# A change to a kernel

A Trainium2 kernel in Tile. Each change is traced through the code before it is run; then its result is given, and at the end why.

## The inputs

From the reference program:

~~~python
D_MODEL = 1024
BATCH = 1
SEQ = 256
DEPTH = 2
N_MEM = 256
EPS = 1e-6
CHUNK = 128
N_BRANCH = 4
S5_WIDTH = 512
S5_GROUP = 16
S5_GROUPS = S5_WIDTH // S5_GROUP
S5_STATE = 64
S5_DT_MIN = 1e-3
S5_DT_MAX = 1e-1
SSD_HEADS = 8
SSD_HEAD_DIM = 64
SSD_WIDTH = SSD_HEADS * SSD_HEAD_DIM
SSD_GROUPS = 2
SSD_HEADS_PER_GROUP = SSD_HEADS // SSD_GROUPS
SSD_STATE = 64
SSD_CONV = 4
SSD_CONV_DIM = SSD_WIDTH + 2 * SSD_GROUPS * SSD_STATE
RET_HEADS = 8
RET_HEAD_DIM = 64
RET_WIDTH = RET_HEADS * RET_HEAD_DIM
ROPE_BASE = 10000.0
LRU_WIDTH = 512
LRU_BLOCKS = 8
LRU_BLOCK = LRU_WIDTH // LRU_BLOCKS
LRU_CONV = 4
LRU_C = 8.0
SECTION_WIDTHS = (S5_WIDTH, SSD_WIDTH, SSD_CONV_DIM, SSD_HEADS,
                  RET_WIDTH, RET_WIDTH, RET_WIDTH, RET_WIDTH,
                  LRU_WIDTH, LRU_WIDTH, N_BRANCH * D_MODEL)
IN_TOTAL = sum(SECTION_WIDTHS)
BRANCH_WIDTH = 512
XA_HEADS = 4
XA_HEAD_DIM = D_MODEL // XA_HEADS
D_FF = 2816
N_EXPERTS = 8
TOP_K = 2
D_FF_EXPERT = 3584
~~~

The reference program's inputs, by name, type and shape:

~~~text
x: float32 [1, 256, 1024]
mem: float32 [1, 256, 1024]
positions: int32 [1, 256]
norm_mix: float32 [2, 1024]
w_in: float32 [2, 1024, 8968]
b_gate: float32 [2, 4096]
s5_lam_re: float32 [2, 32, 64]
s5_lam_im: float32 [2, 32, 64]
s5_b_re: float32 [2, 32, 64, 16]
s5_b_im: float32 [2, 32, 64, 16]
s5_c_re: float32 [2, 32, 16, 64]
s5_c_im: float32 [2, 32, 16, 64]
s5_d: float32 [2, 32, 16]
s5_log_dt: float32 [2, 32]
s5_w_glu: float32 [2, 512, 512]
ssd_conv_w: float32 [2, 4, 768]
ssd_conv_b: float32 [2, 768]
ssd_dt_bias: float32 [2, 8]
ssd_a_log: float32 [2, 8]
ssd_d: float32 [2, 8]
ssd_norm: float32 [2, 512]
ret_norm: float32 [2, 512]
lru_conv_w: float32 [2, 4, 512]
lru_conv_b: float32 [2, 512]
lru_wa: float32 [2, 8, 64, 64]
lru_ba: float32 [2, 512]
lru_wx: float32 [2, 8, 64, 64]
lru_bx: float32 [2, 512]
lru_lam: float32 [2, 512]
w_branch: float32 [2, 4, 512, 1024]
w_out: float32 [2, 1024, 1024]
norm_xa: float32 [2, 1024]
norm_mem: float32 [2, 1024]
xa_wq: float32 [2, 1024, 1024]
xa_wk: float32 [2, 1024, 1024]
xa_wv: float32 [2, 1024, 1024]
xa_wo: float32 [2, 1024, 1024]
norm_ffn: float32 [2, 1024]
ffn_w1: float32 [1, 1024, 2816]
ffn_w3: float32 [1, 1024, 2816]
ffn_w2: float32 [1, 2816, 1024]
moe_router: float32 [1, 1024, 8]
moe_w1: float32 [1, 8, 1024, 3584]
moe_w3: float32 [1, 8, 1024, 3584]
moe_w2: float32 [1, 8, 3584, 1024]
norm_final: float32 [1024]
~~~

## The kernel

This version passes the check below. Parts that the changes do not touch are left out, as marked.

~~~python
import math
from contextlib import ExitStack
from types import SimpleNamespace
import numpy as np
import concourse.bass as bass
import concourse.tile as tile
from concourse import mybir
F32 = mybir.dt.float32
F32R = mybir.dt.float32r
I32 = mybir.dt.int32
AF = mybir.ActivationFunctionType
ALU = mybir.AluOpType
AX = mybir.AxisListType
PSUM = bass.MemoryType.PSUM
P = 128
T = 256
D = 1024
EPS = 1e-6
NL = 2
MB = 33
SPARE = 3
MSP = 4
CAP = 19
RAW, WHI, WLO, LEAD = 6, 5, 4, 2
# ... lines 25 to 30 stand in the diff
C_SCW, C_SCB, C_LCW, C_LCB, C_BA, C_BX, C_LAM, C_SN, C_RN, C_SD, C_AL, C_DTB, C_S5D = (
    0, 24, 30, 46, 50, 54, 58, 62, 66, 70, 74, 82, 90)
NP = 106
N_MIX, N_XA, N_MEM, N_FFN, N_FIN = 0, 2, 4, 6, 8
K_ID, K_TI, K_TS, K_IO, K_SEL, NK = 0, 128, 256, 384, 512, 1536
def f(ap):
    return ap.bitcast(F32)
# ... lines 38 to 44 left out
class Parts:
    def __init__(self, nb):
        self.nb = nb
        self.hi, self.lo = {}, {}
        self.ready = [Event() for _ in range((nb + 3) // 4)]
    def h(self, k, s=slice(None)):
        return self.hi[k // 4][:, k % 4, s]
    def l(self, k, s=slice(None)):
        return self.lo[k // 4][:, k % 4, s]
    def hs(self, k, n):
        return self.hi[k // 4][:, k % 4:k % 4 + n, :]
    def ls(self, k, n):
        return self.lo[k // 4][:, k % 4:k % 4 + n, :]
# ... lines 58 to 60 left out
def together(gens):
    gens = [g for g in gens if g is not None]
    while gens:
        gens = [g for g in gens if next(g, 0) is None]
        if gens:
            yield
class Users:
    def __init__(self, jobs, tiles):
        self.left, self.tiles = len(jobs), tiles
        for j in jobs:
            j.uses.append(self)
class Job:
    def __init__(self, w, c0, n, kb, banks, mm, evac=None, need=None, start=None):
        self.w, self.c0, self.n, self.kb, self.banks = w, c0, n, kb, banks
        self.mm, self.evac, self.start = mm, evac, start
        self.need = need or (lambda k: ())
# ... lines 77 to 82 stand in the diff
class Engine:
    def __init__(self, eng, key, loom):
        self.eng, self.key, self.loom = eng, key, loom
    def __getattr__(self, name):
        fn = getattr(self.eng, name)
        def call(out, *a, **k):
            self.loom.charge(self.key, name, out, a, k)
            return fn(out, *a, **k)
        return call
SETS = {AF.Gelu_apprx_tanh: ("gelu",), AF.Sqrt: ("sqrt",), AF.Silu: ("silu",), AF.Sin: ("sin", "silu"), AF.Exp: ("exp",),
        AF.Tanh: ("exp", "gelu", "silu")}
class Loom:
    LANES = dict(norm=(0.2, 22.06), evac=(0.6, 1046.56), s5=(0.0, 3.12), q=(0.4, 3.12), a=(0.2, 2.0), b=(0.2, 3.12))
    BUSY = 5.5
    def __init__(self):
        self.clk = dict(pe=0.0, dve=0.0, act=0.0, pool=0.0, dma=0.0)
        self.lanes = {n: dict(q=[], cur=None, wait=(), ready=0.0) for n in self.LANES}
        self.now = 0.0
        self.t0 = self.end = 0.0
        self.set = self.last = None
        self.side = 4
        self.tiles = self.want = 0
        self.signals = []
        self.acc = []
    def charge(self, key, name, out, a, k):
        n = out.free_size()
        ins = [x for x in a if isinstance(x, bass.AP)]
# ... lines 110 to 115 stand in the diff
            if s and self.set not in s:
                self.set = s[0]
                c += 1.28
        elif key == "pool":
            c = 0.25 + n * (0.0022 if name == "tensor_tensor" else 0.0009 if name == "memset" else 0.0035)
        elif key == "dma":
            self.clk["dma"] = max(self.clk["dma"], self.now) + out.partition_size() * out.free_nbytes() / 360e3
            self.end = max(self.end, self.clk["dma"] + 2.0)
            return
        else:
            n = max([n] + [x.free_size() for x in ins[:1]])
            fast = name in ("tensor_scalar", "tensor_copy") and not psum
            c = 0.07 + n * (0.0063 if name == "reciprocal" else 0.00052 if fast else 0.00104) + 0.06 * psum
            if any(x.tensor.name == self.last for x in ins):
                c += 0.13
            self.last = out.tensor.name
# ... lines 132 to 134 left out
    def spawn(self, lane, gen):
        e = Event()
        self.lanes[lane]["q"].append((gen, e))
        return e
    def signal(self, e):
        self.signals.append(e)
    def stage(self, ln):
        gen, e = ln["cur"]
        self.t0 = self.end = max(ln["ready"], 0.0)
        self.signals = []
        try:
            y = next(gen)
# ... lines 147 to 152 left out
        ln["ready"], ln["wait"] = end, ()
# ... lines 154 to 159 left out
    def pump(self):
        again = True
        while again:
            again = False
            for rank, (n, (early, queue)) in enumerate(self.LANES.items()):
                ln = self.lanes[n]
                while True:
# ... lines 167 to 170 left out
                    if any(w.t is None for w in ln["wait"]):
                        break
                    if ln["wait"]:
                        ln["ready"] = max([ln["ready"]] + [w.t for w in ln["wait"]])
# ... lines 175 to 177 left out
                    if ln["ready"] > self.now + early or max(self.clk["dve"], self.clk["act"]) > self.now + queue:
                        break
                    self.stage(ln)
                    self.now = max(self.now, self.clk["pe"])
                    again = True
    def until(self, cond):
        self.pump()
        n = 0
        while not cond():
            self.now += 0.25
            self.pump()
            n += 1
            assert n < 4000, f"the order waits for itself at {self.now:.0f}: {[(x, v['cur'] and v['cur'][0].__name__, len(v['wait'])) for x, v in self.lanes.items()]}, {self.tiles} tiles, {self.side} banks"
    def wait(self, events):
        self.until(lambda: all(e.t is not None and e.t <= self.now + 0.1 for e in events))
    def banks(self, n):
        while self.side < n:
            yield
        self.side -= n
    def drain(self):
        self.until(lambda: all(v["cur"] is None and not v["q"] for v in self.lanes.values()))
class Stream:
    def __init__(self, k, items):
        self.k, self.items = k, items
        self.flat = [(j, c) for j in items if isinstance(j, Job) for c in j.chunks()]
# ... lines 203 to 216 stand in the diff
                t = k.m("rawm")
            t = t[:, :nk * j.n]
            k.loom.clk["dma"] = max(k.loom.clk["dma"], k.loom.now) + nk * j.n * 1.43e-3
            k.nc.sync.eng.dma_start(t.rearrange("p (k n) -> p k n", k=nk), src.rearrange("(k p) n -> p k n", p=P))
            self.loaded.append((t, k.loom.clk["dma"] + 2.0, own))
    def high(self):
        k, lm = self.k, self.k.loom
        t, at, _ = self.loaded[len(self.his)]
        hi = k.wh.tile([P, 1024], F32R, tag="whi", name=k.name("whi"))[:, :t.shape[1]]
        lm.t0 = lm.end = max(at, lm.now)
        k.nc.scalar.activation(hi, t, AF.Copy)
        self.his.append((hi, lm.end + 0.1))
# ... lines 229 to 235 stand in the diff
        self.his[i] = None
# ... lines 237 to 248 stand in the diff
        while len(self.ready) <= min(i + self.lead, len(self.flat) - 1):
            n = len(self.ready)
            at = self.loaded[n][1]
            if at > lm.now:
                if n > i:
                    break
                lm.until(lambda: lm.now >= at)
            self.split(n)
            self.load()
    def run(self):
        k, lm = self.k, self.k.loom
        i = 0
        for it in self.items:
            if not isinstance(it, Job):
                it()
                lm.pump()
                continue
            if it.start:
                it.start()
            it.begin.t = lm.now
            acc = None
            for k0, nk in it.chunks():
                self.ahead(i)
                lm.pump()
                if acc is None:
                    while sum(b for b, _ in lm.acc) + it.banks > 4:
                        lm.wait([lm.acc.pop(0)[1]])
                    acc = [k.acc_bank() for _ in range(it.banks)]
                hi, lo, at = self.ready[i]
# ... lines 278 to 287 stand in the diff
                    k.free(u.tiles)
            if it.evac:
                self.emit(it, acc)
            else:
                it.out.t = lm.now
    def emit(self, it, acc):
        lm = self.k.loom
        end = Event()
        end.t = lm.now + 0.2
        def gen():
            yield end
            yield from self.k.room(it.room)
            r = it.evac(acc)
            if r is not None:
                yield from r
            lm.signal(it.out)
        lm.acc.append((it.banks, lm.spawn("evac", gen())))
class Trunk:
    def __init__(self, ctx, tc, a):
        self.tc, self.a = tc, a
        self.loom = Loom()
        raw = tc.nc
        self.raw = raw
        self.nc = SimpleNamespace(**{n: Engine(getattr(raw, n), key, self.loom) for n, key in (
            ("tensor", "pe"), ("vector", "dve"), ("scalar", "act"), ("gpsimd", "pool"), ("sync", "dma"))})
        pool = lambda nm, bufs, **kw: ctx.enter_context(tc.tile_pool(name=nm, bufs=bufs, **kw))
        self.cst = pool("cst", 1)
        self.sm = pool("sm", 2)
        self.accp, self.sidep = pool("acc", 4, space=PSUM), pool("side", 4, space=PSUM)
        self.mp = pool("m", MB)
        self.wr, self.wh, self.wl = pool("wr", RAW), pool("wh", WHI), pool("wl", WLO)
        self.n = 0
        self.has = {n: Event() for n in ("decay", "rope", "bias", "s5")}
    def name(self, s):
        self.n += 1
        return f"{s}_{self.n}"
    def acc_bank(self):
        return self.accp.tile([P, 512], F32, tag="acc", name=self.name("acc"))
    def bank(self):
        yield from self.loom.banks(1)
        return self.sidep.tile([P, 512], F32, tag="side", name=self.name("ps"))
    def warm(self, n):
        ps = yield from self.bank()
        for _ in range(n):
            self.nc.tensor.matmul(ps[:, :P], self.ident, self.ident, start=True, stop=True)
        self.drop()
    def two_banks(self):
        yield from self.loom.banks(2)
        return [self.sidep.tile([P, 512], F32, tag="side", name=self.name("ps")) for _ in range(2)]
    def drop(self, n=1):
        self.loom.side += n
    def m(self, what, dt=F32):
        self.loom.tiles += 1
        assert self.loom.tiles <= MB, f"no tile is left for {what} at {self.loom.now:.0f}"
        return self.mp.tile([P, 1024], dt, tag="m", name=self.name(what))
    def free(self, n=1):
        self.loom.tiles -= n
    def room(self, n):
        self.loom.want += n
        while self.loom.tiles + n > MB:
            yield
        self.loom.want -= n
    def m4(self, what, dt=F32):
        return self.m(what, dt).rearrange("p (b t) -> p b t", b=4)
    def alloc(self, x, i, what):
        x.hi[i], x.lo[i] = self.m4(what + "h", F32R), self.m4(what + "l", F32R)
    def small(self, n, tag, dt=F32, bufs=None):
        return self.sm.tile([P, n], dt, tag=tag, name=self.name(tag), **({"bufs": bufs} if bufs else {}))
# ... lines 356 to 376 left out
        self.scr, self.used = self.m("scr"), 0
# ... lines 378 to 407 left out
        for _ in range(3):
# ... lines 409 to 482 left out
    def sincos(self, out, x, n, eng):
# ... lines 484 to 491 left out
        x2 = x[:, None, :].to_broadcast([P, 2, n])
        eng.tensor_scalar(r, k, -c1, None, op0=ALU.mult)
        eng.tensor_tensor(v(r), v(r), x2, op=ALU.add)
# ... lines 495 to 523 left out
    def derive_s5(self):
# ... lines 525 to 527 left out
        self.used = 0
        v = lambda t: t.rearrange("p (l n) -> p l n", l=NL)
        g = lambda nm: c.tile([P, n2], F32, name=nm)
        step, th, mag, lrs = (self.scratch(n2) for _ in range(4))
        lr, li = (v(self.lam[:, i * n2:i * n2 + n2]) for i in range(2))
        yield from self.exp_acc(step, self.lam[:, 2 * n2:], n2, eng)
        eng.tensor_tensor(v(lrs), lr, v(step), op=ALU.mult)
        eng.tensor_tensor(v(th), li, v(step), op=ALU.mult)
# ... lines 536 to 584 left out
        self.used = 0
# ... lines 586 to 599 left out
        ct, st = self.rope = [c.tile([P, 2, 64], F32, name=f"rope{i}") for i in range(2)]
# ... lines 601 to 604 left out
    def split(self, hi, lo, src, scale=None):
        nc = self.nc
        if scale is None:
            nc.scalar.activation(hi, src, AF.Copy)
            yield
            nc.vector.tensor_tensor(lo, src, f(hi), op=ALU.subtract)
        else:
            nc.scalar.activation(hi, src, AF.Copy, scale=scale)
            yield
            nc.vector.scalar_tensor_tensor(lo, src, scale, f(hi), op0=ALU.mult, op1=ALU.subtract)
    def mm3(self, out, xh, xl, wh, wl, start, stop):
        mm = self.nc.tensor.matmul
        mm(out, xh, wh, start=start, stop=False)
        mm(out, xh, wl, start=False, stop=False)
        mm(out, xl, wh, start=False, stop=stop)
    def lin_tm(self, w, n0, n1, x, kb, ev, extra=None, after=(), free=0):
        jobs = []
        for nb, c0 in enumerate(range(n0, n1, 512)):
            n = min(512, n1 - c0)
            def mm(acc, k, wh, wl, nb=nb, n=n):
                for t in range(2):
                    s = slice(t * P, t * P + P)
                    self.mm3(acc[t][:, :n], x.h(k, s), x.l(k, s), wh, wl, k == 0, k == kb - 1 and extra is None)
                    if k == kb - 1 and extra is not None:
                        extra(nb, acc[t][:, :n])
# ... lines 630 to 636 left out
    def lin_fm(self, w, n0, n1, x, kb, ev, free=0):
        jobs = []
        for c0 in range(n0, n1, 512):
            n = min(512, n1 - c0)
            bs = (n + P - 1) // P
            def mm(acc, k, wh, wl, n=n, bs=bs):
                for b in range(bs):
                    m = min(P, n - b * P)
                    o = slice(b * P, b * P + m)
                    out = acc[b // 2][:m, b % 2 * T:b % 2 * T + T]
                    for i, (ww, xx) in enumerate(((wh, x.h(k)), (wh, x.l(k)), (wl, x.h(k)))):
                        self.nc.tensor.matmul(out, ww[:, o], xx, start=(k == 0 and b % 2 == 0 and i == 0),
                                              stop=(k == kb - 1 and i == 2), skip_group_check=True)
# ... lines 650 to 657 left out
    def norm(self, wi, src, events, x, keep=None):
# ... lines 659 to 686 left out
    def to_fm(self, n, x, nb=8, scale=None, b0=0, what="x"):
# ... lines 688 to 707 left out
    def s5_tables(self, l):
# ... lines 709 to 724 left out
        while k < 64:
# ... lines 726 to 728 left out
            if 2 * k < 64:
                nk = [self.small(16, f"ek{i}")[:, :, None] for i in range(2)]
# ... lines 731 to 735 left out
    def s5_ops(self, l, q):
# ... lines 737 to 740 left out
        B = z1[:, 0:256].rearrange("p (i b h) -> p i b h", i=4, b=4)
# ... lines 742 to 783 left out
        C0 = tc_[:, 512:768].rearrange("p (i b h) -> p i b h", i=2, b=4)
# ... lines 785 to 805 left out
        ps = (yield from self.bank()).rearrange("p (b n) -> p b n", b=4)
# ... lines 807 to 824 left out
    def s5(self, l, U, ready, ys):
        ops, tb = [None] * 4, []
        built, done = [Event() for _ in range(4)], [Event() for _ in range(4)]
# ... lines 828 to 848 left out
    def s5_quarter(self, l, q, tb, ops, U, ys):
# ... lines 850 to 873 left out
        a_, b_ = slice(0, 63), slice(1, 64)
# ... lines 875 to 893 left out
    def s5_in(self, U):
        nc = self.nc
        def ev(b0, ps, n):
            if not U:
                U.append(self.m("s5u").rearrange("p (a c) -> p a c", a=16))
            Uv = U[0].rearrange("p (q b) c -> p q b c", b=4)
            for q in range(4):
                for j in range(4):
                    src = ps[32 * q:32 * q + 32, :, j::4]
                    dst = Uv[32 * (3 - j):32 * (3 - j) + 32, q, b0:b0 + 2, :]
                    nc.scalar.copy(dst, src)
        return ev
    def s5_glu(self, l, ys, yout):
# ... lines 907 to 915 left out
        def ev(b0, ps, n):
            if not b0:
                self.alloc(yout, 0, "y5")
            tg = self.m("s5tg")[:, 0:512].rearrange("p (b t) -> p b t", b=2)
            nc.scalar.activation(tg, ps, AF.Tanh, scale=0.5)
            yield
            nc.vector.scalar_tensor_tensor(tg, tg, 1.0, ys[0][:, b0:b0 + 2, :], op0=ALU.add, op1=ALU.mult)
            yield from self.split(yout.hs(b0, 2), yout.ls(b0, 2), tg, scale=0.5)
            self.free()
            if b0:
                self.free()
                self.loom.signal(yout.ready[0])
# ... lines 928 to 1006 left out
    def ssd(self, l, w_in, x, yout):
        nc = self.nc
        mm = nc.tensor.matmul
        s = {}
        def ev(b0, ps, n):
            if b0 == 6:
                df = self.m("dtf")[:8, :T]
                nc.vector.tensor_copy(df, ps[:8, 0, :])
                yield
                for t in range(2):
                    nc.tensor.transpose(ps[:, 1, 8 * t:8 * t + 8], df[:, t * P:t * P + P], self.ident[:8, :8])
                self.free()
                yield
                s["dt"] = self.small(16, "ddt", bufs=1)
                nc.vector.tensor_copy(s["dt"], ps[:, 1, :16])
                return
            if b0 == 0:
                s["x"] = self.m4("ds")
            if b0 == 4:
                s["bc"] = self.m("dbc").rearrange("p (b t) -> p b t", b=4)
            xc = s["x"][:, b0:b0 + 2, :] if b0 < 4 else s["bc"][:, 0:2, :]
            yield from self.conv(xc, ps, b0, l, C_SCW, C_SCB)
            yield
            if b0 < 4:
                th = self.m("dth")[:, 0:512].rearrange("p (b t) -> p b t", b=2)
            else:
                th = s["bc"][:, 2:4, :]
            nc.scalar.activation(th, xc, AF.Tanh, scale=0.5)
            yield
            nc.vector.scalar_tensor_tensor(xc, th, 1.0, xc, op0=ALU.add, op1=ALU.mult)
            if b0 < 4:
                self.free()
# ... lines 1039 to 1105 left out
        def task():
# ... lines 1107 to 1125 left out
            for b0 in range(0, 4, 2):
                py = (yield from self.bank()).rearrange("p (b t) -> p b t", b=2)
                for b in range(2):
                    for i in range(2):
# ... lines 1130 to 1132 left out
                        kw = dict(skip_group_check=True)
# ... lines 1134 to 1150 left out
            for t in range(2):
                for b in range(4):
                    mm(pq[:, t:t + 1], zt[:, b, t * P:t * P + P], self.ones, start=(b == 0), stop=(b == 3))
            self.free()
            yield from self.room(2)
            self.alloc(yout, 0, "yd")
            for b in range(4):
                yield from self.split(yout.h(b), yout.l(b), y[:, b, :], scale=self.hn[:, l, b:b + 1])
# ... lines 1159 to 1161 left out
            self.drop()
            self.rs = self.small(2, "drs")
            self.rsqrt2(self.rs, ss)
            self.loom.signal(yout.ready[0])
        return jx, jz, task
    def ret(self, l, w_in, x, yout):
        nc = self.nc
        mm = nc.tensor.matmul
        hv = lambda ap: ap.rearrange("p (h e) -> p h e", h=8)
        s = {}
        def evr(w):
            def ev(nb, t, ps, n):
                ct, st = self.rope
                if not t:
                    s["a" + w] = self.m(f"ra{w}").rearrange("p (t n) -> p t n", t=2)
                A = s["a" + w][:, t, :]
                src = hv(ps)
                B = self.m("rb")[:, 0:512]
                nc.vector.tensor_tensor(hv(A), src, ct[:, t, None, :].to_broadcast([P, 8, 64]), op=ALU.mult)
                for hf in range(2):
# ... lines 1182 to 1188 stand in the diff
            if not t:
                s["v"] = self.m("rv").rearrange("p (t n) -> p t n", t=2)
            nc.scalar.copy(s["v"][:, t, :], ps)
        def evg(nb, t, ps, n):
            if not t:
                s["g"] = self.m("rsg").rearrange("p (t n) -> p t n", t=2)
            sg = s["g"][:, t, :]
# ... lines 1196 to 1201 left out
        def to_heads(w):
            A = s["a" + w]
            yield from self.room(1)
            fm = s[w] = self.m4(f"rf{w}")
            for b0 in range(0, 4, 2):
                ps = (yield from self.bank()).rearrange("p (b t) -> p b t", b=2)
                for b in range(2):
                    for t in range(2):
                        nc.tensor.transpose(ps[:, b, t * P:t * P + P], A[:, t, (b0 + b) * P:(b0 + b) * P + P],
                                            self.ident)
                yield
                nc.scalar.copy(fm[:, b0:b0 + 2, :], ps)
                self.drop()
            self.free()
            yield
        def scores():
            yield from self.room(5)
            dtab = [self.m4("rdt") for _ in range(2)]
# ... lines 1220 to 1304 left out
    def gate(self, l, br, x, w_in):
# ... lines 1306 to 1310 left out
        def ev(nb, t, ps, n):
            if t not in tg:
                tg[t] = self.m("tg")
            nc.scalar.activation(tg[t][:, nb * 512:nb * 512 + 512], ps, AF.Tanh, scale=0.5)
        c0 = SEC["gate"] + br * D
        return tg, self.lin_tm(w_in, c0, c0 + D, x, 8, ev, extra=bias, after=(self.has["bias"],))
    def branch(self, l, br, y, tg, merged, first):
        nc = self.nc
        done = []
        def ev(nb, t, ps, n):
            if t not in merged:
                merged[t] = self.m("merged")
            o = slice(nb * 512, nb * 512 + 512)
            g, m = tg[t][:, o], merged[t][:, o]
            one = br == first[nb] and br != 1
            nc.vector.scalar_tensor_tensor(m if one else g, g, 1.0, ps, op0=ALU.add, op1=ALU.mult)
            if one:
                pass
            elif br == first[nb]:
                nc.vector.tensor_scalar(m, g, self.rs[:, t:t + 1], None, op0=ALU.mult)
            elif br != 1:
                nc.vector.tensor_tensor(m, m, g, op=ALU.add)
            else:
                nc.vector.scalar_tensor_tensor(m, g, self.rs[:, t:t + 1], m, op0=ALU.mult, op1=ALU.add)
            done.append(t)
            if len(done) == 4:
                self.free(2)
# ... lines 1338 to 1340 left out
        self.nc.vector.tensor_tensor(h, h, ps, op=ALU.add)
    def mixing(self, l, events, order):
        a, lm = self.a, self.loom
        w_in = a["w_in"][l]
        x = Parts(8)
        yl, yd, yr, y5 = (Parts(4) for _ in range(4))
# ... lines 1347 to 1355 left out
        first = [min(range(4), key=lambda br: order.index(f"{l}b{br}{h}")) for h in "ab"]
# ... lines 1357 to 1365 left out
        jobs = dict(x=jx, gl=jgl, bc=jb[:1], dt=jb[1:], u=ju, q=jq, k=jk, z=jz, v=jv, g=jg)
# ... lines 1367 to 1376 left out
        jobs.update(glu=glu, outa=out[:1], outb=out[1:], norm=spawn("norm", self.norm(N_MIX + l, self.h_tiles(), events, x)),
                    lru=spawn("a", lru()), ssd=spawn("b", ssd()), ret=spawn("a", ret()), build=spawn("s5", build),
                    run=spawn("q", run) + spawn("q", glu_task()), merge=spawn("norm", merge()))
        return {f"{l}{n}": j for n, j in jobs.items()}, [j.out for j in out]
    def mem_jobs(self, l):
        nc = self.nc
        x = [Parts(8), Parts(8)] if l else [Parts(8)] * 2
        kk, vv = {}, {}
# ... lines 1385 to 1406 left out
    def cross(self, l, events, jk, jv, k, v):
        nc, a, lm = self.nc, self.a, self.loom
        mm = nc.tensor.matmul
# ... lines 1410 to 1476 left out
        jobs = dict(xq0=jq[:1], xq1=jq[1:], xo0=wo[:1], xo1=wo[1:], xa=[lambda: lm.spawn("a", task())],
                    xnorm=[lambda: lm.spawn("norm", self.norm(N_XA + l, self.h_tiles(), events, x))])
        return {f"{l}{n}": j for n, j in jobs.items()}, [j.out for j in wo]
    def ffn(self, l, x):
        nc, a, lm = self.nc, self.a, self.loom
        w1, w3, w2 = (a[f"ffn_w{i}"][0] for i in (1, 3, 2))
        hid = Parts(FF // P)
        items, jobs = [], []
        for c0 in range(0, FF, 512):
            w = min(512, FF - c0)
            s = {}
            def ev1(nb, t, ps, n, s=s):
                if not t:
                    s["h"] = self.m("ht").rearrange("p (t n) -> p t n", t=2)
                nc.scalar.activation(s["h"][:, t, :n], ps, AF.Silu)
            def ev3(nb, t, ps, n, s=s):
                ht = s["h"][:, t, :n]
                nc.vector.tensor_tensor(ht, ht, ps, op=ALU.mult)
# ... lines 1495 to 1505 left out
    def moe(self, l, events):
        nc, a, lm = self.nc, self.a, self.loom
        mm = nc.tensor.matmul
        st = SimpleNamespace()
        x = Parts(8)
        st.routed, st.weighted, st.scaled, st.placed = (Event() for _ in range(4))
        st.parts = Event(), Event()
# ... lines 1513 to 1553 left out
        def ev(acc):
            lf = self.m("lf")
            nc.scalar.copy(lf[:NE, :T], acc[0][:NE, 0:T])
            yield
            for t in range(2):
                nc.tensor.transpose(acc[0][:, T + t * NE:T + t * NE + NE], lf[:NE, t * P:t * P + P], self.ident[:NE, :NE])
            self.free()
            yield from self.warm(W3)
            yield
            st.lg = self.small(2 * NE, "lg", bufs=1)
            nc.vector.tensor_copy(st.lg, acc[0][:, T:T + 2 * NE])
        job = Job(a["moe_router"], 0, NE, 8, 1, logits, ev, need=lambda k: (x.ready[k // 4],))
        job.room = 1
        Users([job], 4)
        def route():
# ... lines 1569 to 1572 left out
            sel, comb, slot = (mp.tile([P, 2, NE], F32, name=n) for n in ("sel2", "comb", "slot"))
# ... lines 1574 to 1604 left out
            nc.vector.tensor_tensor(comb, comb, mx[:, :, None].to_broadcast([P, 2, NE]), op=ALU.mult)
            lm.signal(st.weighted)
            yield 20.0
            ps = yield from self.bank()
            nc.tensor.transpose(ps[:2 * NE, 0:P], slot.rearrange("p t e -> p (t e)"), self.ident)
            yield
            m1, m2 = self.small(1, "m1", bufs=1), self.small(1, "m2", bufs=1)
            nc.vector.tensor_reduce(m1[:2 * NE], ps[:2 * NE, 0:P], axis=AX.X, op=ALU.max)
            yield
            nc.tensor.transpose(ps[:1, P:P + 2 * NE], m1[:2 * NE], self.ident[:2 * NE, :2 * NE])
            yield
            st.most = mp.tile([P, 1], I32, name="most")
            nc.vector.tensor_reduce(m2[:1], ps[:1, P:P + 2 * NE], axis=AX.X, op=ALU.max)
            nc.vector.tensor_copy(st.most[:1], m2[:1])
            self.drop()
# ... lines 1620 to 1624 left out
        return keep(), [before], [after, job], st
    def experts(self, st):
        nc, a, lm = self.nc, self.a, self.loom
        mm = nc.tensor.matmul
        nb = FE // 512
        b_ = SimpleNamespace()
        gathered = [[Event(), Event()] for _ in range(NE)]
# ... lines 1632 to 1644 stand in the diff
        def gather(es):
# ... lines 1646 to 1652 stand in the diff
            for t in range(2):
                for i, e in enumerate(es):
                    nc.vector.tensor_scalar(G[:, i, t, :], self.iota, st.slot[:, t, e:e + 1], None, op0=ALU.is_equal)
            lm.signal(st.placed)
            yield
# ... lines 1658 to 1675 stand in the diff
            for i, e in enumerate(es):
                ps = yield from self.bank()
                for t in range(2):
                    nc.tensor.transpose(ps[:, t * P:t * P + P], f(G[:, i, t, :]), self.ident)
                yield
                nc.scalar.copy(b_.G[:, e % 4, :], ps[:, 0:T])
                self.drop()
# ... lines 1683 to 1742 stand in the diff
        late = []
        for e in range(NE):
# ... lines 1745 to 1765 stand in the diff
            s.cap = 1
        s.run()
        self.loom.drain()
    def final(self, done):
        nc, h = self.nc, self.h_tiles()
        yield from self.room(3)
        w, n = self.m("nw"), [self.m(f"n{t}") for t in range(2)]
        nc.sync.dma_start(w, self.a["norms"][N_FIN:N_FIN + 1, :].partition_broadcast(P))
        ss, sc, rs = self.small(4, "e_ss", bufs=1), self.small(2, "n_ss"), self.small(2, "n_rs")
        a, b = slice(0, 512), slice(512, D)
        yield done[0]
# ... lines 1777 to 1781 left out
        yield done[1]
# ... lines 1783 to 1787 left out
        nc.vector.tensor_scalar(sc, sc, 2.0 ** 26 / D, EPS * 2.0 ** 26, op0=ALU.mult, op1=ALU.add)
# ... lines 1789 to 1799 left out
def trunk(tc, a):
    with ExitStack() as ctx:
        k = Trunk(ctx, tc, a)
        lm = k.loom
# ... lines 1804 to 1808 left out
        ready = ()
        for l in range(NL):
            task, jk, jv, kk, vv = k.mem_jobs(l)
# ... lines 1812 to 1819 left out
            more, ready = k.mixing(l, ready, order)
            steps.update(more)
            more, ready = k.cross(l, ready, jk, jv, kk, vv)
# ... lines 1823 to 1827 left out
        task, pre, job, st = k.moe(NL - 1, ready)
# ... lines 1829 to 1831 left out
        k.stream([j for s in items + [pre, last, job] for j in s] + k.experts(st))
# ... lines 1833 to 1848 left out
def layout(inp):
# ... lines 1850 to 1867 left out
    put(C_SD, fm(np.repeat(g["ssd_d"], 64, axis=1)))
    put(C_AL, np.broadcast_to(g["ssd_a_log"][:, None, :], (NL, P, 8)))
    put(C_DTB, np.broadcast_to(g["ssd_dt_bias"][:, None, :], (NL, P, 8)))
    def pairs(v):
        return v.reshape(NL, 4, 4, 2, 64).transpose(0, 3, 4, 2, 1).reshape(NL, P, 16)
    lam = [pairs(v) for v in (g["s5_lam_re"], g["s5_lam_im"], np.repeat(g["s5_log_dt"][:, :, None], 64, axis=2))]
    z[:, :32, C_S5D:C_S5D + 16] = g["s5_d"].reshape(NL, 4, 4, 2, 16).transpose(0, 3, 4, 2, 1).reshape(NL, 32, 16)
    s5 = []
    for nm in ("s5_b_re", "s5_b_im", "s5_c_re", "s5_c_im"):
        w = g[nm] if "_b_" in nm else g[nm].transpose(0, 1, 3, 2)
        s5.append(w.reshape(NL, 4, 4, 2, 64, 16).transpose(0, 3, 4, 2, 1, 5).reshape(NL, P, 4, 4, 16))
    lw = np.zeros((NL, 2, 64, 2, 4, 2, 64), np.float32)
    for i, nm in enumerate(("lru_wa", "lru_wx")):
        w = g[nm].reshape(NL, 4, 2, 64, 64).transpose(0, 2, 3, 1, 4)
# ... lines 1882 to 1884 left out
    pos = g["positions"].reshape(2, P).transpose(1, 0)
    return {
        "x": g["x"].reshape(T, D), "mem": g["mem"].reshape(T, D), "pos": np.ascontiguousarray(pos),
        "norms": np.concatenate([g["norm_mix"], g["norm_xa"], g["norm_mem"], g["norm_ffn"],
                                 g["norm_final"][None, :]], axis=0),
        "pp": z, "lam": np.stack(lam, axis=1).transpose(2, 1, 0, 3).reshape(P, -1), "s5bc": np.stack(s5, axis=3), "lruw": lw.reshape(NL, P, 2, 4, P),
        "kst": kst, "decay": decay, "freq": freq,
# ... lines 1892 to 1899 stand in the diff
    from concourse.bass_utils import run_bass_kernel_spmd
    nc = bacc.Bacc("TRN2", target_bir_lowering=False, num_devices=1)
    arrays = layout(inputs)
    a = {k: nc.dram_tensor(k, v.shape, mybir.dt.from_np(v.dtype), kind="ExternalInput").ap()
         for k, v in arrays.items()}
    a["out"] = nc.dram_tensor("out_0_dram", (T, D), F32, kind="ExternalOutput").ap()
# ... lines 1906 to 1908 left out
    return r.results[0]["out_0_dram"].reshape(1, T, D)
~~~

## The check

Each version is built for the chip and then run in the instruction-level simulator with its race detector on. The run must end, and the outputs must be finite and agree with the reference within bounds. A version can fail by a data race, a semaphore race, a deadlock, NaN or inf, wrong values, a read of memory that it has not written, or a refusal by the build. The simulator fills memory that was never written with NaN and refuses most reads of bytes that still belong to an earlier tile. Tile gives a tile its slot at its first write; tiles of one tag take their slots in the order in which the code first writes them, while other ready work may be reordered; a deadlock over slots is found when the kernel is built. The race detector takes semaphore waits and drains, with what follows from them, as order. Queue order serves between TensorE's matmuls and transposes, except in the row-tile case below; on another engine it does not order a compute instruction's write after an earlier compute instruction's read, whatever the distance. It also counts as data races, when nothing orders them, two engines on one PSUM bank and 32-partition quadrant, reads included; two matmuls from different row tiles of one tiling mode into one bank and quadrant; and two Pool instructions in which different Q7 cores both read or both write the same 16 partitions, the cores being counted from each operand's start partition. A wait on an engine's compute instruction covers its earlier compute instructions. Most reads of SBUF or PSUM bytes last written under another tensor's name are refused, padding included.

## Change 1, to the kernel above

~~~diff
--- before.py
+++ after.py
@@ -25,6 +25,7 @@
 FF = 2816
 FE = 3584
 NE = 8
+CP, C0 = 96, 64
 AHEAD = 1
 W1, W2, W3, W4 = 8, 4, 9, 4
 SEC = dict(u=0, z=512, xbc=1024, dt=1792, q=1800, k=2312, v=2824, g=3336, xl=3848, gl=4360, gate=4872)
@@ -77,6 +78,7 @@
         self.begin, self.out = Event(), Event()
         self.step = 1024 // n
         self.room = 0
+        self.raw = False
         self.uses = []
     def chunks(self):
         return [(k, min(self.step, self.kb - k)) for k in range(0, self.kb, self.step)]
@@ -110,6 +112,9 @@
         psum = any(str(x.space) == bass.MemoryType.PSUM for x in ins)
         if key == "pe":
             c = max(n, 16) * (1 if ins[0].dtype == F32R else 2 if name == "transpose" else 4) / 2400
+            m = ins[0].free_size()
+            if name != "transpose" and ins[0].dtype == F32 and n >= T and m in (32, 64) and ins[0].partition_size() == P:
+                c *= m / P * 1.03
         elif key == "act":
             s = SETS.get(a[1] if len(a) > 1 else None)
             c = 0.24 + n * 0.00047 if psum else 0.09 + n * 0.00084
@@ -203,14 +208,21 @@
         self.loaded, self.his, self.ready = [], [], []
         self.lead = LEAD
         self.cap = 0
+        self.used = dict(raw=0, whi=0, wlo=0)
+        self.done = 0
+        self.parted = sum(not j.raw for j, _ in self.flat)
     def load(self):
         k = self.k
         while len(self.loaded) < len(self.flat):
             j, (k0, nk) = self.flat[len(self.loaded)]
             src = j.w[k0 * P:(k0 + nk) * P, j.c0:j.c0 + j.n]
-            own = sum(o for *_, o in self.loaded[len(self.ready):]) < RAW
+            pools = dict(raw=(k.wr, RAW))
+            if j.raw and self.done >= self.parted:
+                pools.update(whi=(k.wh, WHI), wlo=(k.wl, WLO))
+            own = next((n for n, (_, bufs) in pools.items() if self.used[n] < bufs), None)
             if own:
-                t = k.wr.tile([P, 1024], F32, tag="raw", name=k.name("raw"))
+                t = pools[own][0].tile([P, 1024], F32, tag=own, name=k.name("raw"))
+                self.used[own] += 1
             elif k.loom.tiles + k.loom.want >= self.cap:
                 break
             else:
@@ -229,7 +241,11 @@
     def split(self, i):
         k, lm = self.k, self.k.loom
         j, (k0, nk) = self.flat[i]
-        t, _, own = self.loaded[i]
+        t, at, own = self.loaded[i]
+        if j.raw:
+            self.his.append(None)
+            self.ready.append((t.rearrange("p (k n) -> p k n", k=nk), None, at))
+            return
         while len(self.his) <= i:
             self.high()
         hi, at = self.his[i]
@@ -237,12 +253,16 @@
         lo = k.wl.tile([P, 1024], F32R, tag="wlo", name=k.name("wlo"))[:, :nk * j.n]
         lm.t0 = lm.end = at
         k.nc.vector.tensor_tensor(lo, t, f(hi), op=ALU.subtract)
-        if not own:
-            k.free()
+        self.drop(own)
         v = lambda x: x.rearrange("p (k n) -> p k n", k=nk)
         self.ready.append((v(hi), v(lo), lm.end + 0.2))
-        if len(self.his) == i + 1 < len(self.loaded) and self.loaded[i + 1][1] <= lm.now:
+        if len(self.his) == i + 1 < min(len(self.loaded), self.parted) and self.loaded[i + 1][1] <= lm.now:
             self.high()
+    def drop(self, own):
+        if own:
+            self.used[own] -= 1
+        else:
+            self.k.free()
     def ahead(self, i):
         lm = self.k.loom
         self.load()
@@ -278,10 +298,13 @@
                 for kk in range(nk):
                     lm.wait(it.need(k0 + kk))
                     lm.t0 = lm.end = max(lm.now, at)
-                    it.mm(acc, k0 + kk, hi[:, kk, :], lo[:, kk, :])
+                    it.mm(acc, k0 + kk, hi[:, kk, :], None if it.raw else lo[:, kk, :])
                     lm.now = max(lm.now, lm.clk["pe"])
                 self.ready[i] = None
+                if it.raw:
+                    self.drop(self.loaded[i][2])
                 i += 1
+                self.done = i
             for u in it.uses:
                 u.left -= 1
                 if not u.left:
@@ -1182,7 +1205,7 @@
                     o, i_ = slice(32 * hf, 32 * hf + 32), slice(32 - 32 * hf, 64 - 32 * hf)
                     nc.vector.tensor_tensor(hv(B)[:, :, o], src[:, :, i_],
                                             st[:, t, None, o].to_broadcast([P, 8, 32]), op=ALU.mult)
-                nc.gpsimd.tensor_tensor(A, A, B, op=ALU.add)
+                nc.vector.tensor_tensor(A, A, B, op=ALU.add)
                 self.free()
             return ev
         def evv(nb, t, ps, n):
@@ -1632,13 +1655,12 @@
         done = [Event(), Event()]
         turns = [(0,), (1,), (2, 3), (4, 5), (6, 7)]
         def places(e):
-            b_.xg.append([self.m(f"xg{e}{i}", F32R).rearrange("p (d s) -> p d s", d=8) for i in range(2)])
+            b_.xg.append(self.m(f"xg{e}").rearrange("p (d s) -> p d s", d=8))
         def buffers():
-            lm.until(lambda: lm.tiles + 6 <= MB)
-            h2 = lambda what, dt=F32R: [v for t in (self.m(what, dt),) for v in (t[:, 0:512], t[:, 512:1024])]
+            lm.until(lambda: lm.tiles + 4 <= MB)
+            h2 = lambda what: [v for t in (self.m(what),) for v in (t[:, 0:512], t[:, 512:1024])]
             b_.xg, b_.y = [], []
-            b_.h = [[v.rearrange("p (j s) -> p j s", j=4) for v in h2(f"eh{j}")] for j in range(2)]
-            b_.t = h2("eht", F32)
+            b_.h, b_.t = h2("eh"), h2("eht")
             places(0)
             b_.G = self.m("eg", F32R).rearrange("p (e n) -> p e n", e=4)
             self.cur.cap = MB
@@ -1646,7 +1668,7 @@
             n = len(es)
             for e in es:
                 if len(b_.xg) == e < 3:
-                    yield from self.room(2)
+                    yield from self.room(1)
                     places(e)
             i0 = es[0] % 4
             G = b_.G[:, i0:i0 + n, :].rearrange("p i (t s) -> p i t s", t=2)
@@ -1658,18 +1680,19 @@
             self.cur.lead = LEAD
             step = 4 // n
             for h in range(0, 8, 4):
-                for j, src in enumerate((st.nh, st.nl)):
-                    yield st.parts[j]
-                    for d0 in range(h, h + 4, step):
-                        ps = (yield from self.bank()).rearrange("p (d i s) -> p d i s", d=step, i=n)
+                for d0 in range(h, h + 4, step):
+                    ps = (yield from self.bank())[:, :4 * CP].rearrange("p (d i s) -> p d i s", d=step, i=n)
+                    for j, src in enumerate((st.nh, st.nl)):
+                        yield st.parts[j]
                         for d in range(step):
                             o = slice((d0 + d) * P, (d0 + d) * P + P)
                             for t in range(2):
-                                mm(ps[:, d], src[t][:, o], G[:, :, t, :], start=(t == 0), stop=(t == 1))
-                        yield
-                        for i, e in enumerate(es):
-                            nc.scalar.copy(b_.xg[e % 3][j][:, d0:d0 + step, :], ps[:, :, i, :])
-                        self.drop()
+                                mm(ps[:, d], src[t][:, o], G[:, :, t, :CP], start=(d == j == t == 0),
+                                   stop=(j == 1 and t == 1), skip_group_check=True)
+                    yield
+                    for i, e in enumerate(es):
+                        nc.scalar.copy(b_.xg[e % 3][:, d0:d0 + step, :CP], ps[:, :, i, :])
+                    self.drop()
                 for e in es:
                     lm.signal(gathered[e][h // 4])
             yield
@@ -1683,60 +1706,90 @@
         def scatter(e, py, halves, done=None):
             S = b_.G[:, e % 4, :]
             if not b_.y:
-                yield from self.room(2)
-                b_.y += [self.m(f"ey{i}", F32R) for i in range(2)]
+                yield from self.room(3)
+                b_.y += [self.m("ey"), self.m("eyh", F32R), self.m("eyl", F32R)]
+                nc.gpsimd.memset(b_.y[0][CP:], 0.0)
+            y, yh, yl = b_.y
             yield st.weighted
             for c in halves:
-                o = slice(c * 512, c * 512 + 512)
-                yield from self.split(b_.y[0][:, o], b_.y[1][:, o], py[c])
-                self.drop()
+                nc.scalar.copy(y[:C0, c * 512:c * 512 + 512], py[0][c * C0:c * C0 + C0, :])
+                for q in range(2 * c, 2 * c + 2):
+                    nc.scalar.copy(y[C0:CP, q * 256:q * 256 + 256], py[1][q * 32:q * 32 + 32, 0:256])
+            o = slice(halves[0] * 512, halves[-1] * 512 + 512)
+            if halves[-1]:
+                self.drop(2)
+            yield
+            nc.scalar.copy(yh[:, o], y[:, o])
+            yield
+            nc.vector.tensor_tensor(yl[:, o], y[:, o], f(yh)[:, o], op=ALU.subtract)
             yield
             for t in range(2):
                 for c in halves:
                     o = slice(c * 512, c * 512 + 512)
                     ps = yield from self.bank()
-                    mm(ps, S[:, t * P:t * P + P], b_.y[0][:, o], start=True, stop=False)
-                    mm(ps, S[:, t * P:t * P + P], b_.y[1][:, o], start=False, stop=True)
+                    mm(ps, S[:, t * P:t * P + P], yh[:, o], start=True, stop=False)
+                    mm(ps, S[:, t * P:t * P + P], yl[:, o], start=False, stop=True)
                     yield
                     hc = self.h[:, t, o]
                     nc.vector.scalar_tensor_tensor(hc, ps, st.comb[:, t, e:e + 1], hc, op0=ALU.mult, op1=ALU.add)
                     self.drop()
             if done:
                 lm.signal(done)
+        def product(o2, o4, first, last, x2, x4, w2, w4, halves=(0, 1)):
+            kw = dict(start=first, stop=last, skip_group_check=True)
+            for c in halves:
+                mm(o2(c), x2, w2(c), **kw)
+            for q in range(2 * halves[0], 2 * halves[-1] + 2):
+                mm(o4(q), x4, w4(q), **kw)
         def up(e, b):
             i = (e * nb + b) % 2
             t = lambda: b_.t[i]
-            def mm1(acc, k, wh, wl):
+            def mm1(acc, k, w, _):
                 x = b_.xg[e % 3]
-                self.mm3(acc[0], x[0][:, k, :], x[1][:, k, :], wh, wl, k == 0, k == 7)
-            def ev1(acc):
-                nc.scalar.activation(t(), acc[0], AF.Silu)
-            def ev3(acc):
-                nc.vector.tensor_tensor(t(), t(), acc[0], op=ALU.mult)
+                w = w.rearrange("p (w n) -> p w n", w=2)
+                product(lambda c: acc[0][c * C0:c * C0 + C0, :].rearrange("p (w n) -> p w n", w=2),
+                        lambda q: acc[1][q * 32:q * 32 + 32, 0:256].rearrange("p (w n) -> p w n", w=2),
+                        k == 0, k == 7, x[:, k, :C0], x[:, k, C0:CP],
+                        lambda c: w[:, :, c * 256:c * 256 + 256], lambda q: w[:, :, q * P:q * P + P])
+            def ev(acc):
+                nc.scalar.activation(t()[:, 0:256], acc[0][:, 0:256], AF.Silu)
+                nc.scalar.activation(t()[:, 256:384], acc[1][:, 0:128], AF.Silu)
+                yield
+                nc.vector.tensor_tensor(t()[:, 0:256], t()[:, 0:256], acc[0][:, 256:512], op=ALU.mult)
+                nc.vector.tensor_tensor(t()[:, 256:384], t()[:, 256:384], acc[1][:, 128:256], op=ALU.mult)
                 yield
                 pt = yield from self.bank()
-                for j in range(4):
+                for j in range(3):
                     nc.tensor.transpose(pt[:, j * P:j * P + P], t()[:, j * P:j * P + P], self.ident)
                 yield
-                hh, hl = b_.h[i]
-                yield from self.split(hh, hl, pt.rearrange("p (j s) -> p j s", j=4))
+                nc.vector.tensor_copy(b_.h[i][:, :384], pt[:, :384])
                 self.drop()
             need = lambda k: (gathered[e][k // 4],)
-            return [Job(a["moe_w1"][e], b * 512, 512, 8, 1, mm1, ev1, need),
-                    Job(a["moe_w3"][e], b * 512, 512, 8, 1, mm1, ev3, need)]
+            j = Job(a["moe_w13"][e, b], 0, 1024, 8, 2, mm1, ev, need)
+            j.raw = True
+            return j
         def down(e, b, done, py):
-            jobs = []
-            for c in range(2):
-                def start():
-                    if not py:
-                        lm.until(lambda: lm.side >= 2)
-                        lm.side -= 2
-                        py.extend(self.sidep.tile([P, 512], F32, tag="side", name=self.name("py")) for _ in range(2))
-                def mmd(acc, k, wh, wl, c=c):
-                    hh, hl = b_.h[(e * nb + b) % 2]
-                    self.mm3(py[c], hh[:, k, :], hl[:, k, :], wh, wl, b == 0 and k == 0, b == nb - 1 and k == 3)
-                jobs.append(Job(a["moe_w2"][e, b * 512:b * 512 + 512], c * 512, 512, 4, 0, mmd,
-                                need=lambda k: (done,), start=start))
+            def start():
+                if not py:
+                    lm.until(lambda: lm.side >= 2)
+                    lm.side -= 2
+                    py.extend(self.sidep.tile([P, 512], F32, tag="side", name=self.name("py")) for _ in range(2))
+            def mmd(acc, k, w, _, c=None):
+                x = b_.h[(e * nb + b) % 2]
+                o2, o4 = k % 2 * P + k // 2 * C0, 256 + k * 32
+                c0 = (c or 0) * 512
+                product(lambda c: py[0][c * C0:c * C0 + C0, :], lambda q: py[1][q * 32:q * 32 + 32, 0:256],
+                        b == 0 and k == 0, b == nb - 1 and k == 3, x[:, o2:o2 + C0], x[:, o4:o4 + 32],
+                        lambda c: w[:, c * 512 - c0:c * 512 - c0 + 512],
+                        lambda q: w[:, q * 256 - c0:q * 256 - c0 + 256], (0, 1) if c is None else (c,))
+            w = a["moe_w2"][e, b * 512:b * 512 + 512]
+            kw = dict(need=lambda k: (done,), start=start)
+            if e < NE - 1 or b < nb - 1:
+                jobs = [Job(w, 0, 1024, 4, 0, mmd, **kw)]
+            else:
+                jobs = [Job(w, c * 512, 512, 4, 0, lambda *x, c=c: mmd(*x, c=c), **kw) for c in range(2)]
+            for j in jobs:
+                j.raw = True
             return jobs
         first = turns.pop(0)
         items = [buffers, lambda: lm.spawn("b", wait_for(st.routed, gather(first)))]
@@ -1745,21 +1798,22 @@
             py = []
             for b in range(nb):
                 ups = up(e, b)
-                items += ups + late
-                late = down(e, b, ups[1].out, py)
+                items += [ups] + late
+                late = down(e, b, ups.out, py)
                 if b == nb - 3 and turns and turns[0][0] == e + 1:
                     items.append(lambda es=turns.pop(0): lm.spawn("b", gather(es)))
             if e < NE - 1:
                 late.append(lambda e=e, py=py: lm.spawn("b", scatter(e, py, (0, 1))))
         half = [lambda c=c: lm.spawn("b", scatter(e, py, (c,), done[c])) for c in range(2)]
         return items + [lambda: lm.spawn("norm", self.final(done)), late[0], half[0], late[1], half[1],
-                        lambda: self.free(12)]
+                        lambda: self.free(9)]
     def overflow(self, st):
         nc, raw = self.nc, self.raw
         last = raw.values_load(st.most[0:1, 0:1], min_val=0, max_val=T)
-        with self.tc.If(last > P):
-            nc.vector.tensor_scalar(st.slot, st.slot, float(P), None, op0=ALU.subtract)
-            self.stream(self.experts(st), more=True)
+        for n in (CP, 2 * CP):
+            with self.tc.If(last > n):
+                nc.vector.tensor_scalar(st.slot, st.slot, float(CP), None, op0=ALU.subtract)
+                self.stream(self.experts(st), more=True)
     def stream(self, items, more=False):
         s = self.cur = Stream(self, items)
         if more:
@@ -1892,8 +1946,9 @@
         "before": np.tril(np.ones((NE, NE), np.float32), -1)[None],
         **{n: g[n] for n in ("w_in", "b_gate", "s5_w_glu", "w_branch", "w_out", "xa_wq", "xa_wk", "xa_wv", "xa_wo",
                              "ffn_w1", "ffn_w3", "ffn_w2")},
-        "moe_router": g["moe_router"][0], "moe_w1": g["moe_w1"][0], "moe_w3": g["moe_w3"][0],
-        "moe_w2": g["moe_w2"][0],
+        "moe_router": g["moe_router"][0], "moe_w2": g["moe_w2"][0],
+        "moe_w13": np.stack([g[n][0].reshape(NE, D, FE // 512, 512).swapaxes(1, 2) for n in ("moe_w1", "moe_w3")], 3)
+        .reshape(NE, FE // 512, D, 1024),
     }
 def kernel(**inputs):
     import concourse.bacc as bacc
~~~

### Trace

1. Hunks in order.
- Constants `CP, C0 = 96, 64`: slots per expert, split 64 + 32.
- `Job.raw` and `charge`: a flag and a cost estimate.
- `Stream`: `used`, `done`, `parted`; raw loads may take tags raw, whi, wlo or m; raw chunks skip the hi/lo split; `drop`.
- `evr`: the add `A = A + B` moves from Pool to VectorE.
- `places`, `buffers`: one F32 xg tile per expert; `b_.h`, `b_.t` are F32 halves of one tile each.
- `gather`: hi and lo accumulate in one bank of `4 * CP` columns; copy into `xg[..., :CP]`.
- `scatter`: new tile `y`, a Pool memset of `y[CP:]`, copies from `py[0]`, `py[1]`, split into `yh`, `yl`.
- `product`, `up`, `down`: F32 column-tiled matmuls into two banks; three transposes.
- Item list, `free(9)`, `overflow` with two `If` blocks, `moe_w13` layout.

2. Layout. Each of w1, w3 becomes (NE, 7, D, 512); the stack at axis 3 gives (NE, 7, D, 2, 512), reshaped to 1024 columns. A row of `moe_w13[e, b]` is 512 w1 columns, then 512 w3 columns. With n = 1024, `step` = 1, so an up job has 8 chunks and a down job 4. The two last 512-wide down jobs have `step` 2.

3. Gather, n = 1: step 4, `ps[:, d]` covers columns 96d..96d+95, 384 in all. n = 2: step 2, `ps[:, d]` covers 192 columns. Does one `start` serve several groups? The Trainium skill, PSUM — Partial Sum Buffer, states that the first flagged matmul clears the written-bits of the bank over the quadrants it writes, and that later groups on disjoint columns overwrite at their first matmul. `start=(d == j == t == 0)` fires once, over 128 partitions. d=0, j=0: t=0 overwrites, t=1 adds. d=1, j=0, t=0 finds clear bits and overwrites. All j=1 matmuls add. The sum is nh + nl gathered. The moving operand `G[:, :, t, :CP]` has dim 0 on partitions. `xg` is read only at `:C0` and `C0:CP`, both inside the copied columns.

4. Up matmuls. For k=0, c=0 writes `acc[0]` partitions 0-63 with start, c=1 writes 64-127 with start; each clears only its own quadrants. q=0..3 write `acc[1]` quadrant q, columns 0:256. Can they collide? All stationary operands start at partition 0 with K=128, so there is one row tile; the tiles differ by column and partitions are disjoint. Both operands are F32. Output sizes are 512 and 256 columns, within a bank.

5. Evacuation. `acc[0][c*64+s, 0:256]` is w1 at hidden c*256+n, and columns 256:512 are w3. `acc[1][q*32+s, 0:128]` is w1 at hidden q*128+n for slot 64+s. ScalarE reads the bank, and VectorE reads it in `tensor_tensor(t, t, acc...)`, which depends on the ScalarE write of `t`; Tile also serializes same-bank pairs. Each VectorE op has one PSUM input. Columns 0:384 of `t()` are written on all 128 partitions, and the three transposes and the copy `pt[:, :384]` read exactly those.

6. Down indices. After transposing, `h[p, j*128 + c*64 + s]` is hidden c*256 + j*128 + p. Hidden block k needs j = k%2, c = k//2, which is `o2 = k % 2 * P + k // 2 * C0`: k=0→0, 1→128, 2→64, 3→192. `h[p, 256 + q*32 + s]` is hidden q*128+p, matching `o4 = 256 + k * 32`. In the split job c=1: `c0` = 512, `w2(1)` is columns 0:512, q runs 2,3, giving columns 0:256 and 256:512. `first` holds only at b=0, where all halves are written with start; the split jobs at b=6 only add. The indices agree.

7. Reuse of `b_.h[i]`. Item order is up(0), up(1), down(0), up(2), down(1). `ev` of up(2) writes `h[0]` and is traced after `down(0)` has been traced, since `emit` follows the job's matmuls. `down(b)` waits on `ups.out`. Tile derives the write-after-read wait.

8. Scatter. `py[0][64:128]` is copied to `y[0:64, 512:1024]`, and `py[1][q*32:q*32+32]` to `y[64:96, q*256:...]`. These are ScalarE copies with shifted start partitions, each range starting at 0, 32, 64 or 96 with 32 or 64 partitions; `y[64:96]` and `py[0][64:128]` stay inside their half. Who writes `y[96:128]`? `nc.gpsimd.memset(b_.y[0][CP:], 0.0)`, SBUF, start 96, all 1024 columns, once per stream, never rewritten. So `yh`, `yl` rows 96-127 are zero. `G[:, i, t, :]` is still built at 128 columns, so a token with slot 96..127 scatters zero in this pass and is served by the next `If`, after `slot -= 96`. Three passes cover 288 ≥ 256 slots. Whether `most` is a count or an index is set in lines left out; the comparison keeps its form with P replaced by CP.

9. Last expert. `half[0]` reads `py[0][0:64]` and `py[1][0:64]` on ScalarE, while `late[1]` writes partitions 64-127 of the same banks. The quadrants differ, and Tile serializes same-bank engine pairs within a tensor besides. `drop(2)` runs for halves (0,1) and (1,), not (0,): two banks per expert, matching `lm.side -= 2`.

10. The memset and other Pool work. The `evr` add has left Pool. The VectorE add has `A` and `B` both from partition 0, so no cross-quadrant pair arises.

11. Tile count. Buffers take eh, eht, xg0, eg = 4; xg1, xg2 make 6; ey, eyh, eyl make 9, matching `free(9)`. The old count 2+1+6+1+2 = 12 matches the old constant.

12. Slots in the stream. Can a raw load wait on a slot whose readers come later? For a raw chunk `used` drops after the chunk's matmuls are traced, and loads and frees go in chunk order, so for raw, whi and wlo the oldest tile is released before a newer one needs it. whi and wlo are used only when `done >= parted`, after all split chunks are consumed. The expert jobs come last in the item list, so `parted` is the index of the first raw chunk and `high` is never called on one. In `overflow`, `parted` = 0. F32 and F32R tiles of [P, 1024] are 4 KiB each, so SBUF does not grow. m-tag loads obey `tiles + want < cap`, and `room(1)` registers `want` first. For gather((1,)) at b=4, earlier chunks keep freeing tiles, so the room arrives. Accumulators: 2 banks per up job, two jobs fill the 4. Side banks: `py` 2, `pt` 1, one spare; gather's `yield st.parts[j]` while holding a bank matters only for expert 0, before `py` exists.

13. Weighing. No fault follows from the printed lines. The riskiest new access is the full-partition read `nc.scalar.copy(yh[:, o], y[:, o])`, closed by the memset of `y[CP:]` with the copies into rows 0-95. The remaining risk is a build refusal of the F32 column-tiled matmuls or a slot deadlock from timing, neither shown by the code. The forecast is a pass.

Verdict before the run: it passes the check (chance of passing: 72 in 100).

### Result

The version passed the check.

## Why change 1 passed

A near version deadlocked:

~~~text
DeadlockException: Deadlock detected!
Tile raw_1753_10641 (needed by I-10642, InstDMACopy from kernel.py::231) is waiting for a slot of tag 'whi' of pool 'wh' (bufs=5); all of that tag's slots are held by raw_1749_10633, raw_1750_10635, raw_1751_10637, raw_1752_10639, whi_1743_10611.
If the tiles on a line above must be live at the same time, raise bufs= for their tag or give some of them another tag.
  line 1959, in kernel: with tile.TileContext(nc) as tc:
~~~

From that version to this one:

~~~diff
--- before.py
+++ after.py
@@ -210,4 +210,5 @@
         self.cap = 0
         self.used = dict(raw=0, whi=0, wlo=0)
+        self.done = 0
         self.parted = sum(not j.raw for j, _ in self.flat)
     def load(self):
@@ -217,5 +218,5 @@
             src = j.w[k0 * P:(k0 + nk) * P, j.c0:j.c0 + j.n]
             pools = dict(raw=(k.wr, RAW))
-            if j.raw and len(self.ready) >= self.parted:
+            if j.raw and self.done >= self.parted:
                 pools.update(whi=(k.wh, WHI), wlo=(k.wl, WLO))
             own = next((n for n, (_, bufs) in pools.items() if self.used[n] < bufs), None)
@@ -304,4 +305,5 @@
                     self.drop(self.loaded[i][2])
                 i += 1
+                self.done = i
             for u in it.uses:
                 u.left -= 1
~~~

The easiest place to break was the borrowing of the whi and wlo slots by raw loads. `self.used` counts only tiles taken in `load`. The hi tiles of `high` and the lo tiles of `split` share those tags and are not counted, so borrowing up to `WHI` = 5 fits only once none of them is live.

`if j.raw and self.done >= self.parted:` ensures that. `self.done = i` advances only after a chunk's matmuls are traced, so every reader of a split tile precedes the first borrowed load in the code.

The near version tested `len(self.ready) >= self.parted`. `ahead` fills `ready` up to `lead` chunks early, so the test held while a split chunk still awaited its matmuls. The message fits: raw_1749_10633, raw_1750_10635, raw_1751_10637 and raw_1752_10639 plus whi_1743_10611 hold the 5 slots, and the fifth borrowed tile, raw_1753_10641, waits. The message does not say why whi_1743_10611 is never released; likely its readers, traced after that load, depend on work held behind it.

The rule comes from the message and the code: tiles of a tag that are live together must not exceed `bufs`, and `used` sees only part of them. The deadlock was found at build. A run on the chip: not run.

The trace in hindsight. Step 12 decided it: "whi and wlo are used only when `done >= parted`, after all split chunks are consumed". It did not state that `used` omits the split tiles, which is why the guard is needed, and step 13 ranked the read of `y` above it. The counts hold: 384 and 192 gather columns, `o2` = 0, 128, 64, 192, nine tiles against twelve, 288 slots. Step 8 rested on left-out lines for the meaning of `most`, and step 10 on left-out Pool work. The result settles, for build and simulator only, the doubts on F32 column-tiled matmuls and slot deadlock. It does not show whether the `If` blocks ran.

To carry over. When a change lets new tiles borrow the slots of an existing tag under a hand-kept counter, check which tiles of that tag the counter omits. Check also that the condition for borrowing turns true only after their last readers are traced, not when they are merely prepared.
